# A change to a kernel

A Trainium2 kernel in Tile for eight cores. Each change is traced through the code before it is run; then its result is given, and at the end why.

## The inputs

From the reference program:

~~~python
D_MODEL = 1024
BATCH = 1
SEQ = 1024
DEPTH = 1
DIFF_HEADS = 4
DIFF_HEAD_DIM = 64
DIFF_VAL_DIM = 2 * DIFF_HEAD_DIM
RET_HEADS = 4
RET_KEY_DIM = 64
RET_VAL_DIM = 128
D_FF = 256 * ((8 * D_MODEL // 3 + 255) // 256)
CONV_WIDTH = 3
Q_BLOCK = 128
RET_CHUNK = 128
NORM_EPS = 1e-6
SUBLN_EPS = 1e-5
SPLIT_SIZES = (
    DIFF_HEADS * DIFF_HEAD_DIM,
    DIFF_HEADS * DIFF_HEAD_DIM,
    DIFF_HEADS * DIFF_HEAD_DIM,
    DIFF_HEADS * DIFF_HEAD_DIM,
    DIFF_HEADS * DIFF_VAL_DIM,
    RET_HEADS * RET_KEY_DIM,
    RET_HEADS * RET_KEY_DIM,
    RET_HEADS * RET_VAL_DIM,
    RET_HEADS * RET_VAL_DIM,
    D_MODEL,
    D_MODEL,
)
D_IN = sum(SPLIT_SIZES)
kernel_name = 'hybrid_diffattn_retention_convffn'
_drawn_inputs = setup_float32
def setup_float32(seed: int = 0) -> dict:
    key = jax.random.key(0)
    ks = jax.random.split(key, 20)
    L, D, F = DEPTH, D_MODEL, D_FF
    nrm = lambda k, shape, fan: jax.random.normal(k, shape, jnp.float32) * (fan ** -0.5)
    gain = lambda k, shape: 1.0 + 0.02 * jax.random.normal(k, shape, jnp.float32)
    return {
        'x': jax.random.normal(ks[0], (BATCH, SEQ, D), jnp.float32),
        'g_mix': gain(ks[1], (L, D)),
        'w_in': nrm(ks[2], (L, D, D_IN), D),
        'lam_q1': 0.1 * jax.random.normal(ks[3], (L, DIFF_HEAD_DIM), jnp.float32),
        'lam_k1': 0.1 * jax.random.normal(ks[4], (L, DIFF_HEAD_DIM), jnp.float32),
        'lam_q2': 0.1 * jax.random.normal(ks[5], (L, DIFF_HEAD_DIM), jnp.float32),
        'lam_k2': 0.1 * jax.random.normal(ks[6], (L, DIFF_HEAD_DIM), jnp.float32),
        'g_diff_sub': gain(ks[7], (L, DIFF_VAL_DIM)),
        'w_diff_proj': nrm(ks[8], (L, DIFF_HEADS * DIFF_VAL_DIM, D), DIFF_HEADS * DIFF_VAL_DIM),
        'w_ret_proj': nrm(ks[9], (L, RET_HEADS * RET_VAL_DIM, D), RET_HEADS * RET_VAL_DIM),
        'w_out': nrm(ks[10], (L, D, D), D),
        'g_ffn': gain(ks[11], (L, D)),
        'w_up': nrm(ks[12], (L, D, 2 * F), D),
        'conv_w': nrm(ks[13], (L, CONV_WIDTH, 2 * F), CONV_WIDTH),
        'conv_b': 0.01 * jax.random.normal(ks[14], (L, 2 * F), jnp.float32),
        'w_down': nrm(ks[15], (L, F, D), F),
        'g_final': gain(ks[16], (D,)),
    }
def setup_float32(seed=0):
    import zlib
    import numpy as np
    out = dict(_drawn_inputs(seed))
    spreads = {}
    factors = {'lam_q1': 4.679,
     'lam_k1': 3.392,
     'lam_q2': 8.0,
     'g_diff_sub': 6.256,
     'g_ffn': 4.07,
     'conv_b': 8.0,
     'g_final': 2.861}
    for name, (base, spread) in spreads.items():
        noise = np.random.default_rng([zlib.crc32(name.encode()), seed]).standard_normal(out[name].shape)
        drawn = base * np.exp(spread * noise) if base else spread * noise
        out[name] = __import__('jax').numpy.asarray(drawn.astype(out[name].dtype))
    for name, factor in factors.items():
        out[name] = (out[name] * factor).astype(out[name].dtype)
    return out
def setup_inputs():
    return {k: jnp.asarray(v).astype(jnp.bfloat16) for k, v in setup_float32(0).items()}
~~~

## The kernel

This version passes the check below.

~~~python
import math
from contextlib import ExitStack
import numpy as np
from concourse import bass, mybir
from concourse.bass import Dst, Src
from concourse.bass import RemoteDMATransfer as Transfer
from concourse.libnrt import get_dma_mask_from_physical, logical_to_physical_core_id
from concourse.masks import make_identity
BF = mybir.dt.bfloat16
F32 = mybir.dt.float32
ACT = mybir.ActivationFunctionType
ALU = mybir.AluOpType
ENG = mybir.EngineType
GROUPS = [list(range(8))]
F = 2816
FH = F // 2
NF = FH // 128
LAM_INIT = 0.8 - 0.6 * math.exp(-0.3 * 0)
BIG = 1.0e30
K = 1024
SYNC = mybir.DependencyInfo(mybir.DependencyClass.Sync, mybir.DependencyReason.DATA)
def input_shard_spec():
    return {"w_down": (None, "hbm", None)}
def core_table():
    t = np.zeros((8, 8), np.float32)
    for r in range(8):
        h, p = r // 2, r % 2
        shift = 128.0 * (2 * p - 1)
        lg = math.log(1.0 - 2.0 ** (-5.0 - h))
        t[r, :5] = shift, -shift, -(2.0 ** (-8.0 * (h + 1.0) / 4)), lg, lg * shift
    return t
def phys(arm, r):
    return logical_to_physical_core_id(
        arm.logical - arm.logical % 8 + r, arm.node_id_4, trn_type="TRN2"
    )
def engines(arm, r, n=16):
    m = get_dma_mask_from_physical(arm.pa.phys, phys(arm, r))
    return sum(1 << e for e in [e for e in range(16) if m >> e & 1][:n])
def split_engines(arm, ranks, per):
    taken, out = 0, {}
    for r in sorted(ranks, key=lambda r: (bin(engines(arm, r)).count("1"), r)):
        free = engines(arm, r) & ~taken
        mine = [e for e in range(16) if free >> e & 1][:per]
        assert len(mine) == per
        out[r] = sum(1 << e for e in mine)
        taken |= out[r]
    return out
def kernel(tc, ins, outs):
    nc = tc.nc
    PE, DVE, SC, GP = nc.tensor, nc.vector, nc.scalar, nc.gpsimd
    x = ins["x"][0]
    out = outs[0][0]
    pid = nc.sync.partition_id()
    h = nc.sync.snap(pid // 2)
    p = nc.sync.snap(pid % 2)
    ctx = ExitStack()
    with ctx:
        cons = ctx.enter_context(tc.sbuf_pool(name="cons", bufs=1))
        big = ctx.enter_context(tc.sbuf_pool(name="big", bufs=1))
        def at(shape, name, off):
            return big.tile(shape, BF, name=name, offset=off)
        wg = at([128, 8, 2, 512], "wg", 0)
        wdr = at([128, 2, 4, 512], "wdr", 16 * K)
        wo = at([128, 8, 1024], "wo", 24 * K)
        FG = [(0, 3), (3, 6), (6, 9), (9, 11)]
        wup, o = [], 40 * K
        for a, b in FG:
            wup.append(at([128, 8, 2, (b - a) * 128], f"wup{a}", o))
            o += 4 * K * (b - a)
        xall = at([128, 8, 1024], "xall", o)
        o += 16 * K
        wqk = at([128, 8, 4, 64], "wqk", o)
        wkr = at([128, 8, 2, 64], "wkr", o + 4 * K)
        wV = at([128, 3, 8, 128], "wV", o + 6 * K)
        o_early = o
        xo = [xall[:, i, :] for i in range(4)]
        xT = xall[:, 4:8, :].rearrange("q a n -> q (a n)").rearrange("q (k n) -> q k n", k=8)
        fin = xall
        scal = cons.tile([128, 8], F32, name="scal")
        ident = cons.tile([128, 128], BF, name="ident")
        onesf = cons.tile([128, 128], F32, name="onesf")
        nhalf = cons.tile([128, 8], F32, name="nhalf")
        gtile = cons.tile([128, 128], BF, name="gtile")
        gT = cons.tile([128, 16], F32, name="gT")
        gfin = cons.tile([128, 1024], BF, name="gfin")
        gsub = cons.tile([128, 128], BF, name="gsub")
        lams = cons.tile([128, 4, 64], BF, name="lams")
        lamn = cons.tile([128, 1], F32, name="lamn")
        ctile = cons.tile([128, 128], BF, name="ctile")
        cT = cons.tile([128, 88], F32, name="cT")
        xm = cons.tile([128, 2, 1024], BF, name="xm")
        xTm = cons.tile([128, 8, 2, 128], BF, name="xTm")
        pk = cons.tile([128, 2048], BF, name="pk")
        par = cons.tile([128, 2048], BF, name="par")
        bias = cons.tile([128, 2, 512], F32, name="bias")
        dec = cons.tile([128, 2, 512], F32, name="dec")
        recv = cons.tile([128, 2, 4, 2, 128], BF, name="recv")
        mpar = cons.tile([128, 4, 128], BF, name="mpar")
        h2cat = cons.tile([128, 8, 260], BF, name="h2cat")
        halo = cons.tile([128, 2, 8, 2], BF, name="halo")
        zhalo = cons.tile([128, 8, 2], BF, name="zhalo")
        prt = cons.tile([128, 1024], BF, name="prt")
        x2 = cons.tile([128, 1024], F32, name="x2")
        gmix = h2cat[:].rearrange("q k n -> q (k n)")[:, 0:1024]
        table = nc.inline_tensor(core_table(), name="core_table")
        coll = ctx.enter_context(
            tc.collective(
                replica_groups=GROUPS,
                shared_outs=[
                    t[:] for t in (par, recv, mpar, h2cat, halo, prt, fin)
                ],
                sems=16,
            )
        )
        s_k, s_va, s_rv, s_a, s_r, s_m, s_h2, s_halo, s_p = coll.sems[:9]
        s_f = (None,) + tuple(coll.sems[9:16])
        late = ExitStack()
        att = late.enter_context(tc.sbuf_pool(name="att", bufs=1))
        ps = late.enter_context(tc.psum_pool(name="ps", bufs=2))
        S2 = lambda: ps.tile([128, 2, 512], F32, name="S2")
        A1 = lambda: ps.tile([128, 512], F32, name="a1")
        TR = lambda: ps.tile([128, 8, 128], BF, name="tr")
        TO = lambda: ps.tile([128, 512], F32, name="tr")
        def send(fn):
            for arm in tc.SwitchCoreId([ENG.Pool], n=128):
                fn(arm, arm.logical % 8)
        def to_partner(dst, src, sem):
            send(
                lambda arm, r: coll.remote_dma(
                    dst, src, remote_sem=sem, pid=phys(arm, r ^ 1) % 8,
                    routing_id=arm.pa.rid, dma_engine_mask=engines(arm, r ^ 1),
                )
            )
            coll.wait_inc(sem, 16, acquire=[dst])
        ctx.enter_context(
            tc.manual_schedule(
                engines={ENG.PE, ENG.DVE, ENG.Activation, ENG.Pool, ENG.SP}
            )
        )
        wk = ins["w_in"][0].rearrange("(k q) n -> q k n", q=128)
        recent = []
        later = []
        def ld(dst, src, depth=5):
            d = nc.sync.dma_start(out=dst, in_=src)
            if len(recent) >= depth:
                tc.add_manual_dep(d.ins, recent[-depth].ins.name, SYNC, reason="pace")
            recent.append(d)
            if later:
                sd, ss = later.pop(0)
                nc.sync.dma_start(out=sd, in_=ss)
        nc.scalar.dma_start(
            out=gtile[0:8, :], in_=ins["g_mix"][0].rearrange("(k q) -> k q", q=128)
        )
        nc.scalar.dma_start(
            out=gtile[8:16, :], in_=ins["g_ffn"][0].rearrange("(k q) -> k q", q=128)
        )
        def load_x(i):
            ld(xo[i], x[bass.ds(p * 128 + i * 256, 128), :])
        def load_w(dst, base, n):
            ld(dst, wk[:, :, bass.ds(h * n + base, n)])
        load_x(0)
        nc.sync.dma_start(out=scal[:], in_=table[bass.ds(pid, 1), :].to_broadcast([128, 8]))
        load_w(wqk[:, :, 2, :], 512, 64)
        load_w(wqk[:, :, 3, :], 768, 64)
        load_x(1)
        load_x(2)
        load_x(3)
        load_w(wqk[:, :, 0, :], 0, 64)
        load_w(wqk[:, :, 1, :], 256, 64)
        for j, n in enumerate(("lam_q1", "lam_k1", "lam_q2", "lam_k2")):
            later.append((lams[:, j, :], ins[n][0:1, :].to_broadcast([128, 64])))
        later.append((gsub[:], ins["g_diff_sub"][0:1, :].to_broadcast([128, 128])))
        for j in range(3):
            for g in range(2):
                later.append((
                    ctile[22 * j + 11 * g : 22 * j + 11 * g + 11, :],
                    ins["conv_w"][0, j, bass.ds(p * FH + g * F, FH)].rearrange(
                        "(f q) -> f q", q=128
                    ),
                ))
        for g in range(2):
            later.append((
                ctile[66 + 11 * g : 77 + 11 * g, :],
                ins["conv_b"][0, bass.ds(p * FH + g * F, FH)].rearrange("(f q) -> f q", q=128),
            ))
        load_w(wV[:, 0], 1024, 128)
        load_w(wkr[:, :, 0, :], 1536, 64)
        load_w(wkr[:, :, 1, :], 1792, 64)
        ld(xm[:, 1, :], x[bass.ds(pid * 128, 128), :])
        ld(gmix[:], ins["g_mix"][0:1, :].to_broadcast([128, 1024]))
        ld(xm[:, 0, :], x[bass.ds(h * 256 + 128 - p * 128, 128), :])
        load_w(wV[:, 1], 2048, 128)
        load_w(wV[:, 2], 2560, 128)
        for g in (1, 0):
            for k in range(0, 8, 2):
                ld(
                    wg[:, k : k + 2, g, :],
                    wk[:, k : k + 2, bass.ds(p * 512 + 3072 + 1024 * g, 512)],
                )
        for z, n in ((1, "w_ret_proj"), (0, "w_diff_proj")):
            v = ins[n][0].rearrange("(k q) n -> q k n", q=128)
            for k in (0, 2):
                ld(wdr[:, z, k : k + 2, :], v[:, k : k + 2, bass.ds(p * 512, 512)])
        ld(gfin[:], ins["g_final"][:].unsqueeze(0).to_broadcast([128, 1024]))
        for half in range(2):
            off = p * 512 if half == 0 else 512 - p * 512
            v = ins["w_out"][0][bass.ds(off, 512), :].rearrange("(k q) n -> q k n", q=128)
            for k in range(4):
                ld(wo[:, 4 * half + k, :], v[:, k, :])
        wuv = ins["w_up"][0].rearrange("(k q) n -> q k n", q=128)
        for gi, (a, b) in enumerate(FG):
            for g in range(2):
                for k in range(0, 8, 2):
                    ld(
                        wup[gi][:, k : k + 2, g, :],
                        wuv[:, k : k + 2, bass.ds(p * FH + g * F + a * 128, (b - a) * 128)],
                        4,
                    )
        make_identity(nc, ident[:])
        GP.memset(nhalf[:], -0.5)
        GP.memset(onesf[:], 1.0)
        dist = att.tile([128, 2, 512], F32, name="sb", bufs=2)
        GP.iota(
            dist[:], pattern=[[0, 2], [-256, 4], [-1, 128]], base=768, channel_multiplier=1,
            allow_small_or_imprecise_dtypes=True,
        )
        GP.memset(pk[64:128, 1024:1536], 0.0)
        GP.memset(zhalo[:], 0.0)
        GP.iota(
            dec[:], pattern=[[0, 2], [256, 4], [1, 128]], base=0, channel_multiplier=-1,
            allow_small_or_imprecise_dtypes=True,
        )
        gps = ps.tile([128, 128], BF, name="tr")
        PE.transpose(gps[:, 0:16], gtile[0:16, :], ident[0:16, 0:16])
        DVE.tensor_copy(gT[:], gps[:, 0:16])
        def gTb(j):
            return gT[:, j : j + 4].unsqueeze(2).to_broadcast([128, 4, 128])
        DVE.tensor_scalar(dist[:, 1, :], dist[:, 1, :], scal[:, 0:1], None, ALU.add)
        msk = att.tile([128, 2, 512], F32, name="sb", bufs=2)
        DVE.tensor_scalar(msk[:], dist[:], 0.0, -BIG, ALU.is_lt, ALU.mult)
        junk = att.tile([128, 1024], BF, name="junk")
        def rstd(dst, mean, eps, extra=None):
            ms = att.tile([128, 4], F32, name="ms", bufs=4)
            c = mean.shape[-1]
            GP.tensor_scalar(ms[:, :c], mean, 1.0, eps, ALU.mult, ALU.add)
            if extra is not None:
                GP.tensor_tensor(ms[:, :c], ms[:, :c], extra, ALU.add)
            GP.tensor_tensor(dst, ms[:, :c], nhalf[:, :c], ALU.pow)
        r4 = att.tile([128, 4], F32, name="r4")
        r4h = att.tile([128, 4], F32, name="r4h")
        ss4 = att.tile([128, 4], F32, name="ss4")
        diag = att.tile([128, 4, 128], F32, name="A", bufs=2)
        RB = att.tile([128, 512], F32, name="RB")
        kps, qps = A1(), A1()
        Rps = S2()
        wqkf = wqk[:].rearrange("q k s n -> q k (s n)")
        wkrf = wkr[:].rearrange("q k s n -> q k (s n)")
        def evac_xT(t, dst, j):
            for half in range(2):
                DVE.tensor_tensor(
                    dst(4 * half), t[:, 4 * half : 4 * half + 4, :], gTb(j + 4 * half), ALU.mult
                )
        def xpose(i):
            t = TR()
            for k in range(8):
                PE.transpose(t[:, k, :], xo[i][:, k * 128 : (k + 1) * 128], ident[:])
            SC.activation(junk[:], xo[i], ACT.Square, scale=1.0 / 32, accum_out=ss4[:, i : i + 1])
            rstd(r4[:, i : i + 1], ss4[:, i : i + 1], 1e-6)
            GP.tensor_scalar(diag[:, i, :], ident[:], r4[:, i : i + 1], None, ALU.mult)
            evac_xT(t, lambda k: xT[:, k : k + 4, i * 128 : (i + 1) * 128], 0)
        def kmm(i):
            for k in range(8):
                PE.matmul(
                    kps[:, i * 128 : (i + 1) * 128], wqkf[:, k, 128:256],
                    xT[:, k, i * 128 : (i + 1) * 128], start=(k == 0), stop=(k == 7),
                )
        def rmm(i):
            PE.matmul(
                Rps[:, 0, i * 128 : (i + 1) * 128], onesf[:], diag[:, i, :], start=True, stop=True
            )
        def rcopy(a, b):
            SC.copy(RB[:, a * 128 : b * 128], Rps[:, 0, a * 128 : b * 128])
        def kevac(a, b):
            s = slice(a * 128, b * 128)
            DVE.scalar_tensor_tensor(pk[:, s], kps[:, s], 0.125, RB[:, s], ALU.mult, ALU.mult)
        xpose(0)
        xpose(1)
        kmm(0)
        xpose(2)
        kmm(1)
        rmm(0)
        xpose(3)
        kmm(2)
        rmm(1)
        rmm(2)
        rmm(3)
        rcopy(0, 4)
        kmm(3)
        qT = att.tile([128, 512], BF, name="qT")
        qrT = att.tile([64, 512], BF, name="qrT")
        kevac(0, 4)
        to_partner(par[:, 0:512], pk[:, 0:512], s_k)
        for k in range(8):
            PE.matmul(qps[:], wqkf[:, k, 0:128], xT[:, k, :], start=(k == 0), stop=(k == 7))
        DVE.tensor_tensor(qT[:], qps[:], RB[:], ALU.mult)
        DVE.tensor_scalar(r4h[:], r4[:], 0.5, None, ALU.mult)
        DVE.scalar_tensor_tensor(bias[:], dist[:], scal[:, 2:3], msk[:], ALU.mult, ALU.add)
        def rows(ps_t, s, blocks):
            for i in blocks:
                for k in range(8):
                    PE.matmul(
                        ps_t[:, i * 128 : (i + 1) * 128], xT[:, k, i * 128 : (i + 1) * 128],
                        wV[:, s, k, :], start=(k == 0), stop=(k == 7),
                    )
        def row_evac(dst, ps_t, r):
            for i in range(4):
                sl = slice(i * 128, (i + 1) * 128)
                SC.activation(dst[:, sl], ps_t[:, sl], ACT.Copy, scale=r[:, i : i + 1])
        kv = (pk, par)
        VA, KR, VR = 512, 1024, 1536
        sp, P, sums, es, Am, aTs, oT, ans = {}, {}, {}, {}, {}, {}, {}, {}
        def s_mm(i, s):
            n = (i + 1) * 128
            sp[i, s] = S2()
            for c in range(2):
                PE.matmul(
                    sp[i, s][:, c, 0:n], qT[64 * s : 64 * s + 64, i * 128 : (i + 1) * 128],
                    kv[c][64 * s : 64 * s + 64, 0:n], start=True, stop=True,
                )
        def s_max(i, s):
            n = (i + 1) * 128
            sb = att.tile([128, 2, 512], F32, name="sb", bufs=2)
            nmx = att.tile([128, 1], F32, name="nmx", bufs=4)
            DVE.tensor_tensor_reduce(
                out=sb[:, :, 0:n], in0=sp[i, s][:, :, 0:n], in1=bias[:, :, 512 - n : 512],
                scale=-1.0, scalar=3.0e38, op0=ALU.add, op1=ALU.min, accum_out=nmx[:],
            )
            sp[i, s] = sb, nmx
        def s_exp(i, s):
            n = (i + 1) * 128
            sb, nmx = sp[i, s]
            if s == 0:
                sums[i] = att.tile([128, 2], F32, name="sums", bufs=3)
            P[i, s] = att.tile([128, 2, 512], BF, name=f"P{s}", bufs=2)
            SC.activation(
                P[i, s][:, :, 0:n], sb[:, :, 0:n], ACT.Exp, bias=nmx[:], scale=-1.0,
                accum_out=sums[i][:, s : s + 1],
            )
        def s_mix(i):
            n = (i + 1) * 128
            rc = att.tile([128, 1], F32, name="rc", bufs=2)
            ncf = att.tile([128, 1], F32, name="ncf", bufs=2)
            es[i] = att.tile([128, 1], F32, name="es", bufs=3)
            DVE.reciprocal(rc[:], sums[i][:, 1:2])
            DVE.tensor_scalar(ncf[:], sums[i][:, 0:1], lamn[:], rc[:], ALU.mult, ALU.mult)
            DVE.tensor_scalar(
                es[i][:], sums[i][:, 0:1], sums[i][:, 0:1], 1e-5, ALU.mult, ALU.mult
            )
            Am[i] = att.tile([128, 2, 512], BF, name="A", bufs=2)
            p2 = P[i, 1][:, :, 0:n]
            DVE.tensor_scalar(p2, p2, ncf[:], None, ALU.mult)
            DVE.tensor_tensor(Am[i][:, :, 0:n], p2, P[i, 0][:, :, 0:n], ALU.add)
        def a_t(i):
            m = 2 * (i + 1)
            t = TR()
            aTs[i] = aT = att.tile([128, 8, 128], BF, name="aT", bufs=2)
            for mm in range(m):
                c, j = divmod(mm, i + 1)
                PE.transpose(t[:, mm, :], Am[i][:, c, j * 128 : (j + 1) * 128], ident[:])
            SC.copy(aT[:, 0:m, :], t[:, 0:m, :])
        def a_v(i):
            m = 2 * (i + 1)
            oT[i] = o = TO()
            for mm in range(m):
                c, j = divmod(mm, i + 1)
                PE.matmul(
                    o[:, 0:128], aTs[i][:, mm, :], kv[c][:, VA + j * 128 : VA + (j + 1) * 128],
                    start=(mm == 0), stop=(mm == m - 1),
                )
            sq = att.tile([128, 1], F32, name="dsq", bufs=2)
            rn = att.tile([128, 1], F32, name="drn", bufs=2)
            ans[i] = rn
            SC.activation(
                junk[:, 0:128], o[:, 0:128], ACT.Square, scale=128.0 ** -0.5, accum_out=sq[:]
            )
            GP.tensor_tensor(rn[:], sq[:], es[i][:], ALU.add)
            GP.tensor_tensor(rn[:], rn[:], nhalf[:, 0:1], ALU.pow)
        def a_norm(i):
            an = att.tile([128, 128], BF, name="an", bufs=2)
            DVE.scalar_tensor_tensor(
                an[:], oT[i][:, 0:128], ans[i][:], gsub[:], ALU.mult, ALU.mult
            )
            t = TR()
            PE.transpose(t[:, 0, :], an[:], ident[:])
            ant = att.tile([128, 128], BF, name="ant", bufs=2)
            SC.copy(ant[:], t[:, 0, :])
            def go(arm, r):
                hh, pp = r // 2, r % 2
                coll.remote_dma_fused(
                    [
                        Transfer(
                            dma_engine_mask=engines(arm, 2 * i, 8),
                            srcs=[Src(ant[:])],
                            dsts=[
                                Dst(
                                    recv[:, 0, hh, slot, :], rid=arm.pa.rid,
                                    pnc=phys(arm, q) % 8, write_sem=s_a.sem,
                                )
                                for slot, q in ((1, 2 * i + pp), (0, 2 * i + 1 - pp))
                            ],
                        )
                    ]
                )
            send(go)
        rp = att.tile([128, 4, 2, 512], BF, name="scr")
        rsp = {}
        def r_mm(j):
            w = (4 - j) * 128
            rsp[j] = t = S2()
            for c in range(2):
                PE.matmul(
                    t[:, c, 0:w], kv[c][0:64, KR + j * 128 : KR + (j + 1) * 128],
                    qrT[:, j * 128 : 512], start=True, stop=True,
                )
        def r_mul(j):
            w = (4 - j) * 128
            DVE.tensor_tensor(rp[:, j, :, 0:w], rsp[j][:, :, 0:w], dec[:, :, 0:w], ALU.mult)
        sg = att.tile([128, 512], BF, name="sg")
        def r_out():
            o = A1()
            for i in range(4):
                m = 0
                for j in range(i + 1):
                    for c in range(2):
                        PE.matmul(
                            o[:, i * 128 : (i + 1) * 128],
                            rp[:, j, c, (i - j) * 128 : (i - j + 1) * 128],
                            kv[c][:, VR + j * 128 : VR + (j + 1) * 128],
                            start=(m == 0), stop=(m == 2 * i + 1),
                        )
                        m += 1
            sq = att.tile([128, 4], F32, name="rsq")
            rn = att.tile([128, 4], F32, name="rrn")
            for i in range(4):
                SC.activation(
                    junk[:, 0:128], o[:, i * 128 : (i + 1) * 128], ACT.Square,
                    scale=128.0 ** -0.5, accum_out=sq[:, i : i + 1],
                )
            rstd(rn[:], sq[:], 1e-5)
            return o, rn
        def r_send(o, rn):
            rr = att.tile([128, 4, 128], BF, name="qT")
            t = TR()
            for i in range(4):
                DVE.scalar_tensor_tensor(
                    rr[:, i, :], o[:, i * 128 : (i + 1) * 128], rn[:, i : i + 1],
                    sg[:, i * 128 : (i + 1) * 128], ALU.mult, ALU.mult,
                )
                PE.transpose(t[:, i, :], rr[:, i, :], ident[:])
            rt = att.tile([128, 4, 128], BF, name="rt")
            SC.copy(rt[:], t[:, 0:4, :])
            def go(arm, r):
                hh, pp = r // 2, r % 2
                masks = split_engines(arm, [2 * i for i in range(4)], 4)
                coll.remote_dma_fused(
                    [
                        Transfer(
                            dma_engine_mask=masks[2 * i],
                            srcs=[Src(rt[:, i, :])],
                            dsts=[
                                Dst(
                                    recv[:, 1, hh, slot, :], rid=arm.pa.rid,
                                    pnc=phys(arm, q) % 8, write_sem=s_r.sem,
                                )
                                for slot, q in ((1, 2 * i + pp), (0, 2 * i + 1 - pp))
                            ],
                        )
                        for i in range(4)
                    ]
                )
            send(go)
        rm = att.tile([128, 2], F32, name="rm")
        ssm = att.tile([128, 2], F32, name="ssm")
        xg = [att.tile([128, 1024], BF, name="xn", bufs=2) for _ in range(2)]
        def mid_sq(s):
            SC.activation(
                junk[:], xm[:, s, :], ACT.Square, scale=1.0 / 32, accum_out=ssm[:, s : s + 1]
            )
        def mid_t(s):
            t = TR()
            for k in range(8):
                PE.transpose(t[:, k, :], xg[s][:, k * 128 : (k + 1) * 128], ident[:])
            SC.copy(xTm[:, :, s, :], t[:])
        gy = {}
        def gate_mm(g, c):
            if c % 2 == 0:
                gy[g] = A1()
            for k in range(8):
                PE.matmul(
                    gy[g][:, (c % 2) * 256 : (c % 2) * 256 + 256],
                    wg[:, k, g, c * 128 : (c + 1) * 128],
                    xTm[:, k].rearrange("q s n -> q (s n)"),
                    start=(k == 0), stop=(k == 7),
                )
            if c % 2:
                SC.activation(
                    tg[:, g, c - 1 : c + 1, :], gy[g][:].rearrange("q (c n) -> q c n", c=2),
                    ACT.Tanh, scale=0.5,
                )
        mid_sq(1)
        mid_sq(0)
        for s in (1, 0):
            GP.tensor_tensor(xg[s][:], xm[:, s, :], gmix, ALU.mult)
        rstd(rm[:], ssm[:], 1e-6)
        lj = att.tile([128, 64], F32, name="lj")
        ls = att.tile([128, 2], F32, name="ls")
        le = att.tile([128, 2], F32, name="le")
        for j in range(2):
            DVE.tensor_tensor_reduce(
                out=lj[:], in0=lams[:, 2 * j, :], in1=lams[:, 2 * j + 1, :],
                scale=1.0, scalar=0.0, op0=ALU.mult, op1=ALU.add, accum_out=ls[:, j : j + 1],
            )
        SC.activation(le[:], ls[:], ACT.Exp)
        DVE.scalar_tensor_tensor(
            lamn[:], le[:, 1:2], -LAM_INIT, le[:, 0:1], ALU.add, ALU.subtract
        )
        DVE.tensor_scalar(gsub[:], gsub[:], 1.0 - LAM_INIT, None, ALU.mult)
        de = rp[:, 0:2].rearrange("q a c n -> q (a c n)").bitcast(F32).rearrange(
            "q (c n) -> q c n", c=2
        )
        vaps = A1()
        rows(vaps, 0, range(4))
        row_evac(pk[:, VA : VA + 512], vaps, r4)
        to_partner(par[:, VA : VA + 512], pk[:, VA : VA + 512], s_va)
        s_mm(3, 0)
        s_mm(3, 1)
        s_max(3, 0)
        s_max(3, 1)
        s_exp(3, 0)
        s_exp(3, 1)
        krps = A1()
        for k in range(8):
            PE.matmul(krps[:], wkrf[:, k, :], xT[:, k, :], start=(k == 0), stop=(k == 7))
        s_mm(2, 0)
        s_mm(2, 1)
        s_max(2, 0)
        s_exp(2, 0)
        vrps = A1()
        rows(vrps, 1, range(4))
        s_mix(3)
        s_max(2, 1)
        s_exp(2, 1)
        DVE.scalar_tensor_tensor(
            pk[0:64, KR : KR + 512], krps[64:128, :], 0.125, RB[64:128, :], ALU.mult, ALU.mult
        )
        row_evac(pk[:, VR : VR + 512], vrps, r4)
        to_partner(par[:, KR:2048], pk[:, KR:2048], s_rv)
        DVE.tensor_tensor(qrT[:], krps[0:64, :], RB[0:64, :], ALU.mult)
        a_t(3)
        s_mm(1, 0)
        s_mm(1, 1)
        grps = A1()
        rows(grps, 2, (0, 1))
        for s in (1, 0):
            DVE.tensor_scalar(xg[s][:], xg[s][:], rm[:, s : s + 1], None, ALU.mult)
        a_v(3)
        s_mix(2)
        s_max(1, 0)
        s_exp(1, 0)
        rows(grps, 2, (2, 3))
        s_max(1, 1)
        s_exp(1, 1)
        a_norm(3)
        a_t(2)
        s_mm(0, 0)
        s_mm(0, 1)
        mid_t(1)
        SC.activation(de[:, 0, :], dec[:, 0, :], ACT.Exp, scale=scal[:, 3:4])
        SC.activation(de[:, 1, :], dec[:, 1, :], ACT.Exp, scale=scal[:, 3:4], bias=scal[:, 4:5])
        for c in range(2):
            DVE.scalar_tensor_tensor(
                dec[:, c, :], dec[:, c, :], scal[:, 1:2] if c else 0.0, de[:, c, :],
                ALU.is_ge, ALU.mult,
            )
        s_max(0, 0)
        s_exp(0, 0)
        s_max(0, 1)
        s_exp(0, 1)
        a_v(2)
        mid_t(0)
        gr2 = att.tile([128, 2, 512], BF, name="RB")
        grn, grt = gr2[:, 0, :], gr2[:, 1, :]
        DVE.tensor_tensor(
            grn.rearrange("q (i n) -> q i n", i=4), grps[:].rearrange("q (i n) -> q i n", i=4),
            r4h[:].unsqueeze(2).to_broadcast([128, 4, 128]), ALU.mult,
        )
        SC.activation(grt, grn, ACT.Tanh)
        r_mm(0)
        r_mm(1)
        tg = att.tile([128, 2, 4, 256], BF, name="tg")
        gate_mm(1, 0)
        a_norm(2)
        r_mul(0)
        s_mix(1)
        r_mul(1)
        r_mm(2)
        r_mm(3)
        a_t(1)
        r_mul(2)
        r_mul(3)
        s_mix(0)
        gate_mm(1, 1)
        a_v(1)
        a_t(0)
        DVE.scalar_tensor_tensor(sg[:], grt, 1.0, grn, ALU.add, ALU.mult)
        o, rn = r_out()
        a_v(0)
        a_norm(1)
        gate_mm(1, 2)
        a_norm(0)
        gate_mm(1, 3)
        r_send(o, rn)
        for c in range(4):
            gate_mm(0, c)
        coll.wait_inc(s_r, 32, acquire=[recv[:, 1]])
        coll.wait_inc(s_a, 64, acquire=[recv[:, 0]])
        cps = ps.tile([128, 128], BF, name="tr")
        PE.transpose(cps[:, 0:88], ctile[0:88, :], ident[0:88, 0:88])
        DVE.tensor_copy(cT[:], cps[:, 0:88])
        def proj(z, c, y, cw=None):
            cw = c if cw is None else cw
            for hh in range(4):
                PE.matmul(
                    y[:, c, :], wdr[:, z, hh, cw * 128 : (cw + 1) * 128],
                    recv[:, z, hh].rearrange("q s n -> q (s n)"),
                    start=(hh == 0), stop=(hh == 3),
                )
        def Y():
            return S2()[:].rearrange("q a n -> q (a n)").rearrange("q (c n) -> q c n", c=4)
        mr = att.tile([128, 4, 256], BF, name="P0", bufs=2)
        yr = Y()
        for c in range(4):
            proj(1, c, yr)
        DVE.scalar_tensor_tensor(mr[:], tg[:, 1], 1.0, yr, ALU.add, ALU.mult)
        mall = att.tile([128, 2, 4, 128], BF, name="P1", bufs=2)
        for c in range(4):
            ya = (A1, A1, TO, TO)[c]()
            proj(0, 0, ya[:].rearrange("q (c n) -> q c n", c=2), c)
            ma = att.tile([128, 256], BF, name="ma", bufs=2)
            DVE.scalar_tensor_tensor(ma[:], tg[:, 0, c, :], 1.0, ya[:, 0:256], ALU.add, ALU.mult)
            DVE.tensor_tensor(
                mall[:, :, c, :], ma[:].rearrange("q (s n) -> q s n", s=2),
                mr[:, c, :].rearrange("q (s n) -> q s n", s=2), ALU.add,
            )
        to_partner(mpar[:], mall[:, 0], s_m)
        xp = [S2(), S2()]
        for half in range(2):
            src = mall[:, 1] if half == 0 else mpar[:]
            for n in range(2):
                for k in range(4):
                    PE.matmul(
                        xp[n][:, 0, :], src[:, k, :],
                        wo[:, 4 * half + k, n * 512 : (n + 1) * 512],
                        start=(half == 0 and k == 0), stop=(half == 1 and k == 3),
                    )
        xs = att.tile([128, 2], F32, name="xs")
        r2 = att.tile([128, 1], F32, name="r2")
        h2n = att.tile([128, 1024], BF, name="xn", bufs=2)
        for n in range(2):
            sl = slice(n * 512, n * 512 + 512)
            DVE.scalar_tensor_tensor(
                x2[:, sl], xp[n][:, 0, :], 0.5, xm[:, 1, sl], ALU.mult, ALU.add
            )
            SC.activation(
                junk[:, sl], x2[:, sl], ACT.Square, scale=1.0 / 32, accum_out=xs[:, n : n + 1]
            )
        rstd(r2[:], xs[:, 0:1], 1e-6, extra=xs[:, 1:2])
        SC.activation(h2n[:, 0:512], x2[:, 0:512], ACT.Copy, scale=r2[:])
        DVE.tensor_scalar(h2n[:, 512:1024], x2[:, 512:1024], r2[:], None, ALU.mult)
        t = TR()
        for k in (4, 5, 6, 7, 0, 1, 2, 3):
            PE.transpose(t[:, k, :], h2n[:, k * 128 : (k + 1) * 128], ident[:])
        for half in (1, 0):
            DVE.tensor_tensor(
                h2cat[:, 4 * half : 4 * half + 4, 132:260], t[:, 4 * half : 4 * half + 4, :],
                gTb(8 + 4 * half), ALU.mult,
            )
        h2e = att.tile([128, 8, 2], BF, name="h2e")
        DVE.tensor_copy(h2e[:], h2cat[:, :, 258:260])
        def send_h2(arm, r):
            coll.remote_dma_fused(
                [
                    Transfer(
                        dma_engine_mask=engines(arm, r ^ 1),
                        pieces=[
                            (
                                [Src(h2cat[:, k, 132:260])],
                                [
                                    Dst(
                                        h2cat[:, k, 2:130], rid=arm.pa.rid,
                                        pnc=phys(arm, r ^ 1) % 8, write_sem=s_h2.sem,
                                    )
                                ],
                            )
                            for k in range(8)
                        ],
                    )
                ]
            )
            nxt = (r + 1) % 8
            dst = [(nxt, 1), (r if r % 2 == 0 else (r + 2) % 8, 0)]
            coll.remote_dma_fused(
                [
                    Transfer(
                        dma_engine_mask=engines(arm, nxt, 8),
                        srcs=[Src((zhalo if r == 7 else h2e)[:])],
                        dsts=[
                            Dst(
                                halo[:, slot], rid=arm.pa.rid, pnc=phys(arm, q) % 8,
                                write_sem=s_halo.sem,
                            )
                            for q, slot in dst
                        ],
                    )
                ]
            )
        send(send_h2)
        coll.wait_inc(s_h2, 16, acquire=[h2cat[:, :, 2:130]])
        coll.wait_inc(s_halo, 16, acquire=[halo[:]])
        late.close()
        ff = ctx.enter_context(tc.sbuf_pool(name="ff", bufs=2, reuse_waits="tile"))
        fp = ctx.enter_context(tc.psum_pool(name="fp", bufs=2, reuse_waits="tile"))
        wdn = [
            at([128, NF, 512], "wdn0", o_early),
            at([128, NF, 512], "wdn1", 0),
        ]
        wdv = ins["w_down"][0].rearrange("(f q) n -> q f n", q=128)
        for n in range(2):
            for a, b in FG:
                ld(wdn[n][:, a:b, :], wdv[:, a:b, n * 512 : (n + 1) * 512])
        def cw(j, g, f):
            c = j * 22 + g * 11 + f
            return cT[:, c : c + 1]
        act = ff.tile([128, NF, 2, 128], BF, name="act", bufs=1)
        us, zs = {}, {}
        def up(f, lo, hi):
            gi = [i for i, (a, e) in enumerate(FG) if a <= f < e][0]
            fo = f - FG[gi][0]
            for g in range(2):
                if (f, g) not in us:
                    us[f, g] = fp.tile([128, 2, 130], F32, name="u", bufs=4)
                u = us[f, g][:].rearrange("q s n -> q (s n)")
                for k in range(8):
                    PE.matmul(
                        u[:, lo:hi], wup[gi][:, k, g, fo * 128 : (fo + 1) * 128],
                        h2cat[:, k, lo:hi], start=(k == 0), stop=(k == 7),
                    )
        def conv(f):
            for g in range(2):
                u = us[f, g]
                t1 = ff.tile([128, 2, 128], F32, name=f"t1{g}")
                t2 = ff.tile([128, 2, 128], F32, name=f"t2{g}")
                z = zs[f, g] = ff.tile([128, 2, 128], F32, name=f"z{g}")
                SC.activation(
                    t1[:], u[:, :, 2:130], ACT.Identity, scale=cw(2, g, f), bias=cw(3, g, f)
                )
                DVE.scalar_tensor_tensor(
                    t2[:], u[:, :, 1:129], cw(1, g, f), t1[:], ALU.mult, ALU.add
                )
                DVE.scalar_tensor_tensor(
                    z[:], u[:, :, 0:128], cw(0, g, f), t2[:], ALU.mult, ALU.add
                )
        def gate(f):
            sl = ff.tile([128, 2, 128], F32, name="sl")
            SC.activation(sl[:], zs[f, 0][:], ACT.Silu)
            GP.tensor_tensor(act[:, f], sl[:], zs[f, 1][:], ALU.mult)
        up(0, 132, 260)
        up(1, 132, 260)
        DVE.tensor_copy(h2cat[:, :, 0:2], halo[:, 0])
        DVE.tensor_copy(h2cat[:, :, 130:132], halo[:, 1])
        up(0, 0, 132)
        up(1, 0, 132)
        for f in range(NF):
            if f > 1:
                up(f, 0, 260)
            conv(f)
            if f:
                gate(f - 1)
        gate(NF - 1)
        dpar = fp.tile([128, 2, 512], F32, name="d")
        for f in range(NF):
            for n in range(2):
                PE.matmul(
                    dpar[:, n, :], act[:, f, 0, :], wdn[n][:, f, :],
                    start=(f == 0), stop=(f == NF - 1),
                )
        po = ff.tile([128, 1024], BF, name="po", bufs=1)
        SC.copy(po[:, 0:512], dpar[:, 0, :])
        DVE.tensor_copy(po[:, 512:1024], dpar[:, 1, :])
        to_partner(prt[:], po[:], s_p)
        down = fp.tile([128, 2, 512], F32, name="d")
        y = ff.tile([128, 1024], F32, name="y", bufs=1)
        yg = ff.tile([128, 1024], F32, name="yg", bufs=1)
        yo = ff.tile([128, 1024], BF, name="yo", bufs=1)
        yj = ff.tile([128, 512], BF, name="yj", bufs=1)
        ys = ff.tile([128, 4], F32, name="ys", bufs=1)
        yt = ff.tile([128, 4], F32, name="yt", bufs=1)
        xr = ff.tile([128, 1024], F32, name="xr", bufs=1)
        CH = [(0, 512), (512, 768), (768, 1024)]
        for ci, (a, b) in enumerate(CH):
            n, o = divmod(a, 512)
            for f in range(NF):
                PE.matmul(
                    down[:, n, o : o + b - a], act[:, f, 1, :], wdn[n][:, f, o : o + b - a],
                    start=(f == 0), stop=(f == NF - 1),
                )
            if ci == 0:
                DVE.tensor_tensor(xr[:], x2[:], prt[:], ALU.add)
            DVE.tensor_tensor(y[:, a:b], down[:, n, o : o + b - a], xr[:, a:b], ALU.add)
            SC.activation(
                yj[:, 0 : b - a], y[:, a:b], ACT.Square, scale=1.0 / 32,
                accum_out=ys[:, ci : ci + 1],
            )
            DVE.tensor_tensor(yg[:, a:b], y[:, a:b], gfin[:, a:b], ALU.mult)
            if ci == 0:
                GP.tensor_scalar(yt[:, 0:1], ys[:, 0:1], 1.0, 1e-6, ALU.mult, ALU.add)
            else:
                GP.tensor_tensor(
                    yt[:, ci : ci + 1], yt[:, ci - 1 : ci], ys[:, ci : ci + 1], ALU.add
                )
        GP.tensor_tensor(yt[:, 3:4], yt[:, 2:3], nhalf[:, 0:1], ALU.pow)
        SC.activation(yo[:, 0:384], yg[:, 0:384], ACT.Copy, scale=yt[:, 3:4])
        DVE.tensor_scalar(yo[:, 384:1024], yg[:, 384:1024], yt[:, 3:4], None, ALU.mult)
        for arm in tc.SwitchCoreId([ENG.Pool, ENG.SP], n=128):
            r = arm.logical % 8
            if r:
                coll.remote_dma(
                    fin[:, r, :], yo[:], remote_sem=s_f[r], pid=phys(arm, 0) % 8,
                    routing_id=arm.pa.rid, dma_engine_mask=engines(arm, 0),
                )
            else:
                nc.sync.dma_start(out=out[0:128, :], in_=yo[:])
                for q in range(1, 8):
                    n = bin(get_dma_mask_from_physical(phys(arm, q), arm.pa.phys)).count("1")
                    coll.wait_inc(s_f[q], n, acquire=[fin[:, q, :]])
                    nc.sync.dma_start(out=out[q * 128 : (q + 1) * 128, :], in_=fin[:, q, :])
~~~

## The check

Each version is built for the chip and then run in the instruction-level simulator with its race detector on. The run must end, and the outputs must be finite and agree with the reference within bounds. A version can fail by a data race, a semaphore race, a deadlock, NaN or inf, wrong values, a read of memory that it has not written, or a refusal by the build. The simulator fills memory that was never written with NaN and refuses most reads of bytes that still belong to an earlier tile. Tile gives a tile its slot at its first write; tiles of one tag take their slots in the order in which the code first writes them, while other ready work may be reordered; a deadlock over slots is found when the kernel is built. The race detector takes semaphore waits and drains, with what follows from them, as order. Queue order serves between TensorE's matmuls and transposes, except in the row-tile case below; on another engine it does not order a compute instruction's write after an earlier compute instruction's read, whatever the distance. It also counts as data races, when nothing orders them, two engines on one PSUM bank and 32-partition quadrant, reads included; two matmuls from different row tiles of one tiling mode into one bank and quadrant; and two Pool instructions in which different Q7 cores both read or both write the same 16 partitions, the cores being counted from each operand's start partition. A wait on an engine's compute instruction covers its earlier compute instructions. Most reads of SBUF or PSUM bytes last written under another tensor's name are refused, padding included.

## Change 1, to the kernel above

~~~diff
--- before.py
+++ after.py
@@ -321,7 +321,13 @@
         sp, P, sums, es, Am, aTs, oT, ans = {}, {}, {}, {}, {}, {}, {}, {}
         def s_mm(i, s):
             n = (i + 1) * 128
-            sp[i, s] = S2()
+            if i == 0 and s == 1:
+                sp[i, s] = sp["both"][:, :, 128:256]
+            else:
+                t = S2()
+                sp[i, s] = t[:]
+                if i == 0:
+                    sp["both"] = t
             for c in range(2):
                 PE.matmul(
                     sp[i, s][:, c, 0:n], qT[64 * s : 64 * s + 64, i * 128 : (i + 1) * 128],
@@ -548,6 +554,8 @@
         vrps = A1()
         rows(vrps, 1, range(4))
         s_mix(3)
+        SC.activation(de[:, 0, :], dec[:, 0, :], ACT.Exp, scale=scal[:, 3:4])
+        SC.activation(de[:, 1, :], dec[:, 1, :], ACT.Exp, scale=scal[:, 3:4], bias=scal[:, 4:5])
         s_max(2, 1)
         s_exp(2, 1)
         DVE.scalar_tensor_tensor(
@@ -570,54 +578,52 @@
         rows(grps, 2, (2, 3))
         s_max(1, 1)
         s_exp(1, 1)
-        a_norm(3)
         a_t(2)
         s_mm(0, 0)
         s_mm(0, 1)
+        a_norm(3)
         mid_t(1)
-        SC.activation(de[:, 0, :], dec[:, 0, :], ACT.Exp, scale=scal[:, 3:4])
-        SC.activation(de[:, 1, :], dec[:, 1, :], ACT.Exp, scale=scal[:, 3:4], bias=scal[:, 4:5])
-        for c in range(2):
-            DVE.scalar_tensor_tensor(
-                dec[:, c, :], dec[:, c, :], scal[:, 1:2] if c else 0.0, de[:, c, :],
-                ALU.is_ge, ALU.mult,
-            )
+        gr2 = att.tile([128, 2, 512], BF, name="RB")
+        grn, grt = gr2[:, 0, :], gr2[:, 1, :]
+        DVE.tensor_tensor(
+            grn.rearrange("q (i n) -> q i n", i=4), grps[:].rearrange("q (i n) -> q i n", i=4),
+            r4h[:].unsqueeze(2).to_broadcast([128, 4, 128]), ALU.mult,
+        )
+        s_mix(1)
         s_max(0, 0)
         s_exp(0, 0)
         s_max(0, 1)
         s_exp(0, 1)
         a_v(2)
+        r_mm(0)
         mid_t(0)
-        gr2 = att.tile([128, 2, 512], BF, name="RB")
-        grn, grt = gr2[:, 0, :], gr2[:, 1, :]
-        DVE.tensor_tensor(
-            grn.rearrange("q (i n) -> q i n", i=4), grps[:].rearrange("q (i n) -> q i n", i=4),
-            r4h[:].unsqueeze(2).to_broadcast([128, 4, 128]), ALU.mult,
-        )
+        for c in range(2):
+            DVE.scalar_tensor_tensor(
+                dec[:, c, :], dec[:, c, :], scal[:, 1:2] if c else 0.0, de[:, c, :],
+                ALU.is_ge, ALU.mult,
+            )
+        a_norm(2)
         SC.activation(grt, grn, ACT.Tanh)
-        r_mm(0)
+        r_mul(0)
         r_mm(1)
         tg = att.tile([128, 2, 4, 256], BF, name="tg")
+        a_t(1)
+        r_mm(2)
+        s_mix(0)
+        r_mul(1)
         gate_mm(1, 0)
-        a_norm(2)
-        r_mul(0)
-        s_mix(1)
-        r_mul(1)
-        r_mm(2)
+        a_v(1)
         r_mm(3)
-        a_t(1)
+        a_t(0)
+        gate_mm(1, 1)
         r_mul(2)
         r_mul(3)
-        s_mix(0)
-        gate_mm(1, 1)
-        a_v(1)
-        a_t(0)
+        a_norm(1)
         DVE.scalar_tensor_tensor(sg[:], grt, 1.0, grn, ALU.add, ALU.mult)
+        a_v(0)
         o, rn = r_out()
-        a_v(0)
-        a_norm(1)
+        a_norm(0)
         gate_mm(1, 2)
-        a_norm(0)
         gate_mm(1, 3)
         r_send(o, rn)
         for c in range(4):
~~~

### Trace

1. Hunks in order.
 - `s_mm`: (0,0) allocates one `S2` tile, stored as `sp["both"]`. (0,1) takes `sp["both"][:, :, 128:256]` in place of a tile of its own; tag S2 loses one allocation.
 - The two `de` Exps on SC move up, after `s_mix(3)`.
 - The tail is reordered: `a_norm(3)` after `s_mm(0,1)`; gr2 (tag RB) and `s_mix(1)` before `s_max(0,0)`; the `dec` update after `mid_t(0)`; then r_mm, r_mul, a_t, a_v, a_norm and gate_mm interleaved differently. Tags touched include S2, a1, tr, RB, A, drn, aT.

2. Shapes of the new slice. `sp["both"]` is [128,2,512] F32, two banks, c selecting the bank. `sp[0,0]` is `t[:]`, and with n=128 it uses columns 0:128 of each bank. `sp[0,1]` is [128,2,128], columns 128:256. `sp[i, s][:, :, 0:n]` in `s_max` fits both. The columns are disjoint, so no value is overwritten, and each matmul is a whole group (`start=True, stop=True`). By the Trainium skill's PSUM page the second `start` clears written-bits of the bank, not data; nothing accumulates there, so the numbers survive.

3. Are the matmuls sharing a bank ordered? The operands are `qT[64 * s : 64 * s + 64, ...]` and `kv[c][64 * s : 64 * s + 64, 0:n]`. For s=0 they start at partition 0, K=64; for s=1 at partition 64, K=64. The Trainium skill's TensorE page takes the row position from the operands' start partition, so these are row tiles 0 and 64 of one mode. The output has 128 partitions, all four quadrants. The PE sequence is:
 - s=0,c=0: row tile 0, first bank
 - s=0,c=1: row tile 0, second bank
 - s=1,c=0: row tile 64, first bank
 - s=1,c=1: row tile 64, second bank
 The first and third share a bank and all quadrants; so do the second and fourth.

4. Does any wait fall between them? `s_mm(0, 0)` and `s_mm(0, 1)` are adjacent lines. The first PE write waits for the S2 slot (step 6); the later three use the same tile and need no slot. `qT`, `pk` and `par` were ready long before. The first reader of the tile, `s_max(0, 0)`, comes after both calls. Tile leaves two TensorE writes in queue order alone, with row tiles the stated exception. The Trainium skill's PSUM page says different row tiles may not access one bank at once and software must synchronise them. No line does, and the check counts this pair as a race.

5. Did the earlier rows have it? (3,0)/(3,1), (2,0)/(2,1) and (1,0)/(1,1) each take separate S2 tiles, hence separate banks. Only i=0 shares.

6. S2 slots, with Rps in 0: (3,0) 1, (3,1) 0, (2,0) 1, (2,1) 0, (1,0) 1, (1,1) 0, both 1, r0 0, r1 1, r2 0, r3 1. `both` needs `s_max(1,0)`; r0 needs `s_max(1,1)`; r1 needs both s_max of i=0; r2 needs `r_mul(0)`; r3 needs `r_mul(1)`. Each is issued earlier, so no cycle.

7. Tag tr from a_v(3): o3 B, a_t(2) A, a_norm(3) B after its DVE read of o3, mid_t(1) A, a_v(2) B, mid_t(0) A, a_norm(2) B, a_t(1) A, a_v(1) B, a_t(0) A, a_norm(1) B, a_v(0) A, a_norm(0) B, r_send A. Every release precedes its reuse. drn: a_v(1) follows a_norm(3), and a_v(0) follows a_norm(2).

8. Tag a1: grps 1, gy 0, r_out 1, next gy 0, then slot 1 after `r_send`: unchanged. `tg` is named before `gate_mm(1, 0)`.

9. `de` moved: it reads `dec` (iota) and `scal`, and writes the bytes of `rp`. The `dec` update reads `de` before `r_mul(0)` and `r_mul(1)` overwrite it, all on DVE within tracked tiles. gr2 over RB: the last RB read is `qrT`, earlier. Am[1] needs `a_t(3)`, earlier; Am[0] needs `a_t(2)`, earlier. These places close.

10. Weighing: the reordering shows no cycle or stale read. The shared i=0 score tile puts row tiles 0 and 64 into the same bank and quadrants with queue order only, on every schedule. The forecast is a data race reported at `s_mm(0, 1)`.

Verdict before the run: it fails with a data race (chance of passing: 4 in 100).

### Result

The version failed with a data race.

~~~text
concourse.bass_interp.WorkerRaceCondition: Worker process crashed during simulation: 1 (exit code 1), 2 (exit code 1), 5 (exit code 1), 6 (exit code 1), 7 (exit code 1), 8 (exit code 1)
Worker 1 raised bass_rust.PsumBankConflict: PSUM bank conflict (core 0): PE WRITE(S2_1011) and the earlier PE WRITE(S2_1011) both use PSUM bank 6, partitions 0-31, and nothing orders them: the earlier instruction is PE instruction #428 and engine PE is only synchronized with PE instructions through #330. PSUM collision: two Tensor Engine matmuls from different row tiles (stationary operands at SBUF partitions 0 and 64, tiling mode 64x128) write the same PSUM bank quadrant (partitions 0-127 and 0-127) without ordering. The PE array runs different row tiles of one tiling mode concurrently; on tr [cut]
Prior Instruction I-1012 :  PE Matmult wait:S[DVE_88]>=38 out=[dt.float32@S2_1011_set:[[1024, 128], [1, 128]]] in=[dt.bfloat16@pk_127_set:[[2048, 64], [1, 128]], dt.bfloat16@qT_361_set:[[512, 64], [1, 128]]] start_tensor_calc=True stop_tensor_calc=True tile_size=(64, 128) tile_position=(0, 0) ldweights=False  layer=timed_kernel
Current Instruction I-1014 :  PE Matmult out=[dt.float32@S2_1011_set+128:[[1024, 128], [1, 128]]] in=[dt.bfloat16@pk_127_set+131072:[[2048, 64], [1, 128]], dt.bfloat16@qT_361_set+32768:[[512, 64], [1, 128]]] start_tensor_calc=True stop_tensor_calc=True tile_size=(64, 128) tile_position=(64, 0) ldweights=False  layer=timed_kernel
Prior Instruction Traceback:
File "kernel.py", line 582, in kernel
s_mm(0, 0)
File "kernel.py", line 332, in s_mm
PE.matmul(
~~~

## Trying a fix

Steps 3 and 4 of the trace already found this fault. The prior instruction I-1012 and the current one I-1014 are the c=0 matmuls of s=0 and s=1, at `tile_position` (0, 0) and (64, 0), both into bank 6 of `S2_1011`. A repair must put each head's row tile in its own bank.

~~~diff
--- before.py
+++ after.py
@@ -322,11 +322,10 @@
         def s_mm(i, s):
             n = (i + 1) * 128
-            if i == 0 and s == 1:
-                sp[i, s] = sp["both"][:, :, 128:256]
+            if i == 0:
+                if s == 0:
+                    sp["both"] = S2()
+                sp[i, s] = sp["both"][:, s, 0:256].rearrange("q (c n) -> q c n", c=2)
             else:
-                t = S2()
-                sp[i, s] = t[:]
-                if i == 0:
-                    sp["both"] = t
+                sp[i, s] = S2()[:]
             for c in range(2):
                 PE.matmul(
~~~

Head s now fills bank s of the shared tile, with c choosing columns 0:128 or 128:256, so both writes to a bank come from one row tile and queue order serves. Each group is a single matmul, so the second `start` harms no sum. The view keeps shape [128, 2, 128], and the S2 sequence stays that of step 6. What remains is a fault in the reordered tail that the first one hid; recounting its slots shows none. Chance of passing: 88 in 100.

The patched version passed the check.

The run confirms the cure: each bank of the shared i=0 tile now takes one row tile, with no added wait. The shared allocation and reordered tail both stay. The tail passed only together with this patch, so it is not proven alone, and the patched version was not run on a chip. The try's "must put each head's row tile in its own bank" is too strong: a wait between the pair would also serve.

## Why change 1 failed

The deciding rule is on the Trainium skill's PSUM page: TensorE queue order does not keep different row tiles apart in one bank and quadrant, so software must synchronize them. Before change 1 each `s_mm` call took its own `S2()` tile, so the two heads never met in a bank without a wait.

A chip would be harmed too: the same page measures error 1004 for such writes at four or more fp32 columns, and these write 128. This kernel on a chip is not run.

The trace in hindsight. The verdict was right. Steps 3 and 4 decided it, and they hold: the run reported the collision at the shared i=0 tile, on the second head's first matmul. It also settles the question raised in step 4, whether anything orders the pair: PE was synchronized with itself only through #330. The slot and tag recounts of steps 6 to 9 concern reordering that the patch leaves alone; the patched version passed, which agrees with their finding of no cycle or stale read.

To carry over. When a change packs matmul outputs into one PSUM tile, list each matmul's operand start partition and output bank, and check that different row tiles of one tiling mode never share a bank and quadrant without a wait or an explicit drain, even where their columns are disjoint.
